# A change to a kernel

A Trainium2 kernel in Tile for eight cores. Each change is traced through the code before it is run; then its result is given, and at the end why.

## The inputs

From the reference program:

~~~python
D_MODEL = 1024
BATCH = 1
SEQ = 1024
DEPTH = 1
CHUNK = 64
HEAD_DIM = 64
D_MIX = D_MODEL
ROPE_THETA = 10000.0
NORM_EPS = 1e-6
SUBLN_EPS = 1e-5
NEG_INF = -1e30
SWA_WIDTH = D_MIX // 2
SWA_HEADS = SWA_WIDTH // HEAD_DIM
SWA_KV_HEADS = 2
SWA_GROUP = SWA_HEADS // SWA_KV_HEADS
SWA_WINDOW = 128
SWA_WINDOW_CHUNKS = SWA_WINDOW // CHUNK
DIFF_WIDTH = D_MIX - SWA_WIDTH
DIFF_HEADS = DIFF_WIDTH // (2 * HEAD_DIM)
Q_BLOCK = 128
Q_A = SWA_HEADS * HEAD_DIM
K_A = SWA_KV_HEADS * HEAD_DIM
V_A = SWA_KV_HEADS * HEAD_DIM
G_A = SWA_WIDTH
Q_B = DIFF_HEADS * 2 * HEAD_DIM
K_B = DIFF_HEADS * 2 * HEAD_DIM
V_B = DIFF_HEADS * 2 * HEAD_DIM
G_B = DIFF_WIDTH
IN_COLS = [Q_A, K_A, V_A, G_A, Q_B, K_B, V_B, G_B]
SPLITS = [int(v) for v in np.cumsum(IN_COLS)[:-1]]
D_IN = int(sum(IN_COLS))
kernel_name = "hymba_swa_sink_diffattn_gated_trunk"
_drawn_inputs = setup_float32
def setup_float32(seed: int = 0) -> dict:
    key = jax.random.key(0)
    ks = jax.random.split(key, 12)
    f32 = jnp.float32
    x = jax.random.normal(ks[0], (BATCH, SEQ, D_MODEL), f32)
    norm_w = 1.0 + 0.02 * jax.random.normal(ks[1], (DEPTH, D_MODEL), f32)
    w_in = jax.random.normal(ks[2], (DEPTH, D_MODEL, D_IN), f32) * D_MODEL ** -0.5
    sinks = 0.5 * jax.random.normal(ks[3], (DEPTH, SWA_HEADS), f32)
    lambda_q1 = 0.1 * jax.random.normal(ks[4], (DEPTH, HEAD_DIM), f32)
    lambda_k1 = 0.1 * jax.random.normal(ks[5], (DEPTH, HEAD_DIM), f32)
    lambda_q2 = 0.1 * jax.random.normal(ks[6], (DEPTH, HEAD_DIM), f32)
    lambda_k2 = 0.1 * jax.random.normal(ks[7], (DEPTH, HEAD_DIM), f32)
    subln_w = 1.0 + 0.02 * jax.random.normal(ks[8], (DEPTH, 2 * HEAD_DIM), f32)
    w_o = jax.random.normal(ks[9], (DEPTH, D_MIX, D_MODEL), f32) * D_MIX ** -0.5
    final_norm_w = 1.0 + 0.02 * jax.random.normal(ks[10], (D_MODEL,), f32)
    return {"x": x, "norm_w": norm_w, "w_in": w_in, "sinks": sinks,
            "lambda_q1": lambda_q1, "lambda_k1": lambda_k1,
            "lambda_q2": lambda_q2, "lambda_k2": lambda_k2,
            "subln_w": subln_w, "w_o": w_o, "final_norm_w": final_norm_w}
def setup_float32(seed=0):
    import zlib
    import numpy as np
    out = dict(_drawn_inputs(seed))
    spreads = {}
    factors = {'norm_w': 3.843,
     'sinks': 64.0,
     'lambda_k1': 5.688,
     'lambda_q2': 6.038,
     'subln_w': 25.096,
     'final_norm_w': 8.493}
    for name, (base, spread) in spreads.items():
        noise = np.random.default_rng([zlib.crc32(name.encode()), seed]).standard_normal(out[name].shape)
        drawn = base * np.exp(spread * noise) if base else spread * noise
        out[name] = __import__('jax').numpy.asarray(drawn.astype(out[name].dtype))
    for name, factor in factors.items():
        out[name] = (out[name] * factor).astype(out[name].dtype)
    return out
def setup_inputs():
    return {k: jnp.asarray(v).astype(jnp.bfloat16) for k, v in setup_float32(0).items()}
~~~

## The kernel

This version passes the check below. Lines that stand in the diff are not repeated here, as marked.

~~~python
import numpy as np
import ml_dtypes
from concourse import mybir
import concourse.bass as bass
from concourse.libnrt import get_dma_mask_from_physical, logical_to_physical_core_id
F32 = mybir.dt.float32
BF = mybir.dt.bfloat16
AF = mybir.ActivationFunctionType
ALU = mybir.AluOpType
AX = mybir.AxisListType
POOL = mybir.EngineType.Pool
G8 = [list(range(8))]
D, S = 1024, 1024
QK, VB, QA, KVA, GG = 0, 512, 768, 1024, 1152
WC = 1664
def input_shard_spec():
    return {"x": (None, ("core_b", "hbm"), None)}
def _rope_table():
    pos = np.arange(S, dtype=np.float32)
    inv = (1.0 / (np.float32(10000.0) ** (np.arange(0, 64, 2, dtype=np.float32) / np.float32(64)))).astype(np.float32)
    f = pos[:, None] * inv[None, :]
    return np.concatenate([np.cos(f), np.sin(f)], axis=1).astype(np.float32)
def _consts():
    eye = np.eye(128, dtype=np.float32)
    mk = np.zeros((128, 128), np.float32)
    mk[:64, 64:] = -1e30
    return np.concatenate([eye, -eye, mk, mk.T], axis=1).astype(ml_dtypes.bfloat16)
def _halo_mask():
    m = np.zeros((8, 2, 128), np.float32)
    m[0, :, 64:] = -1e30
    m[4, :, 64:] = -1e30
    return m.reshape(8, 256).astype(ml_dtypes.bfloat16)
def kernel(tc, ins, outs):
    nc = tc.nc
    x, w, wo, out = ins["x"][0], ins["w_in"][0], ins["w_o"][0], outs[0][0]
    rope_d = nc.inline_tensor(_rope_table(), name="rope_tab")
    const_d = nc.inline_tensor(_consts(), name="const_tab")
    hmask_d = nc.inline_tensor(_halo_mask(), name="hmask_tab")
    with tc.sbuf_pool(name="sb", bufs=1) as sb, tc.sbuf_pool(name="wk", bufs=3) as wk, \
            tc.psum_pool(name="ps", bufs=1) as ps:
        def T(shape, dt, name):
            return sb.tile(shape, dt, name=name)
# ... lines 43 to 55 stand in the diff
            def arms():
                for arm in tc.SwitchCoreId(engines=[POOL], n=128):
                    me, base = arm.logical % 8, arm.logical - arm.logical % 8
                    ph = [logical_to_physical_core_id(base + r, arm.node_id_4) for r in range(8)]
                    def send(r, dst, src, s):
                        mask = get_dma_mask_from_physical(ph[me], ph[r])
                        cc.remote_dma(dst, src, remote_sem=s, local_sem=sem[16], pid=ph[r] % 8, routing_id=arm.pa.rid,
                                      dma_engine_mask=mask)
                        sent[arm.logical] += bin(mask).count("1")
                    cur[0] = arm.logical
                    yield me, me % 4, me // 4, send
            ld = nc.sync.dma_start
            xo = [T([128, D], BF, f"xo{f}") for f in range(2)]
            for f in range(2):
                ld(out=xo[f][:], in_=x[f * 128:(f + 1) * 128, :])
            cst = T([128, 512], BF, "cst")
            nw8 = T([8, 128], BF, "nw8")
            nc.scalar.dma_start(out=nw8[:], in_=ins["norm_w"][0].rearrange("(k p) -> k p", p=128))
            nc.scalar.dma_start(out=cst[:], in_=const_d[:, :])
            ident, nident, mqk, mkq = (cst[:, j * 128:(j + 1) * 128] for j in range(4))
            pid = nc.sync.partition_id()
            ra = pid % 4
            cb = pid // 4
            wt = T([128, 8, WC], BF, "wt")
            def wload(dst, n, src, k0, k1):
                return ld(out=wt[:, k0:k1, dst:dst + n], in_=w[k0 * 128:k1 * 128, src].rearrange("(k p) c -> p k c", p=128))
            for k in range(0, 8, 4):
                wload(QK, 256, bass.ds(cb * 256 + 1280, 256), k, k + 4)
                wload(QK + 256, 256, bass.ds(cb * 256 + 1792, 256), k, k + 4)
                if k == 0:
                    rp = T([128, 2, 64], F32, "rp")
                    ld(out=rp[:], in_=rope_d[bass.ds(ra * 256, 256), :].rearrange("(f p) c -> p f c", f=2))
            wload(VB, 256, bass.ds(cb * 256 + 2304, 256), 0, 8)
            wload(QA, 256, bass.ds(cb * 256, 256), 0, 8)
            wload(KVA, 64, bass.ds(cb * 64 + 512, 64), 0, 8)
            wload(KVA + 64, 64, bass.ds(cb * 64 + 640, 64), 0, 8)
            hmask = T([1, 256], BF, "hmask")
# ... lines 93 to 116 stand in the diff
            nc.gpsimd.memset(mhalf[:], -0.5)
            ones = T([1, 64], BF, "ones")
# ... lines 119 to 128 stand in the diff
            def rsq(a, n):
                nc.gpsimd.tensor_tensor(out=a, in0=a, in1=mhalf[:, 0:n], op=ALU.pow)
            def warmup(n):
                p = bank("warmp")
                for _ in range(n):
                    nc.tensor.matmul(p[:], lhsT=warm[:, 0:128], rhs=warm[:], start=True, stop=True)
            warmup(7)
            nwp = bank("nwp", [128, 8], BF)
            nc.tensor.transpose(nwp[:], nw8[:], ident[0:8, 0:8])
            nwT = T([128, 8], F32, "nwT")
            nc.vector.tensor_copy(out=nwT[:], in_=nwp[:])
            hT = [T([128, 8, 128], BF, f"hT{f}") for f in range(2)]
            r_o, r2, rt_o = [], [], []
            for f in range(2):
                ss = T([128, 1], F32, f"ss{f}")
                r = T([128, 1], F32, f"r{f}")
                junk = wk.tile([128, D], BF, name="junk")
                nc.scalar.activation(out=junk[:], in_=xo[f][:], func=AF.Square, accum_out=ss[:])
                nc.gpsimd.tensor_scalar(out=r[:], in0=ss[:], scalar1=1.0 / D, scalar2=1e-6, op0=ALU.mult, op1=ALU.add)
                rsq(r[:], 1)
                r_o.append(r)
                tp = bank(f"xT{f}", [128, 8, 128], BF, "s")
                for k in range(8):
                    nc.tensor.transpose(tp[:, k, :], xo[f][:, k * 128:(k + 1) * 128], ident)
                for c in range(2):
                    nc.vector.tensor_tensor(out=hT[f][:, 4 * c:4 * c + 4], in0=tp[:, 4 * c:4 * c + 4, :],
                                            in1=nwT[:, 4 * c:4 * c + 4].unsqueeze(2).to_broadcast([128, 4, 128]), op=ALU.mult)
            warmup(3)
            for f in range(2):
                t = T([128, 96], F32, f"rt{f}")
                nc.vector.tensor_scalar(out=t[:, 0:64], in0=rp[:, f, :], scalar1=r_o[f][:], scalar2=None, op0=ALU.mult)
                nc.vector.tensor_scalar(out=t[:, 64:96], in0=rp[:, f, 32:64], scalar1=r_o[f][:], scalar2=-1.0, op0=ALU.mult, op1=ALU.mult)
                rt_o.append(t)
            def rope(p, nh, t):
                pv = p.rearrange("p (h z d) -> p h z d", h=nh, z=2)
                A = wk.tile([128, 8, 2, 32], F32, name="ropeA")
                B = wk.tile([128, 8, 2, 32], F32, name="ropeB")
                nc.vector.tensor_tensor(out=A[:, 0:nh], in0=pv, in1=t[:, 0:32].unsqueeze(1).unsqueeze(1).to_broadcast([128, nh, 2, 32]), op=ALU.mult)
                for z in range(2):
                    s3 = (t[:, 64:96] if z == 0 else t[:, 32:64]).unsqueeze(1).to_broadcast([128, nh, 32])
                    nc.vector.tensor_tensor(out=B[:, 0:nh, z, :], in0=pv[:, :, 1 - z, :], in1=s3, op=ALU.mult)
                return A[:].rearrange("p h z d -> p h (z d)"), B[:].rearrange("p h z d -> p h (z d)")
            def proj(out_, f, c0, n, ks=range(8)):
                for k in ks:
                    nc.tensor.matmul(out_, lhsT=hT[f][:, k, :], rhs=wt[:, k, c0:c0 + n], start=(k == 0), stop=(k == 7))
            for f in range(2):
                t = T([128, 2], F32, f"r2_{f}")
# ... lines 176 to 184 stand in the diff
                    proj(pqk[f][:], f, QK, 512, ks)
            pv_ = [bank(f"pv{f}", [128, 256]) for f in range(2)]
            for f in range(2):
                proj(pv_[f][:], f, VB, 256)
            qf = [T([128, 4, 64], F32, f"qf{f}") for f in range(2)]
            for f in range(2):
                A, B = rope(pqk[f][:], 8, rt_o[f])
                qh, ql, kh = (a2q[f][:, :, c:c + 64] for c in (0, 64, 128))
# ... lines 193 to 198 stand in the diff
                        send(4 * b + j, qk_r[f][:, a, :], a2q[f][:, j, :], sem[f])
                cc.wait_inc(sem[f], 64, acquire=[qk_r[f][:]])
                if f == 0:
                    for g in range(2):
                        nc.scalar.activation(out=a2v[:, :, g, 0:128], in_=pv_[g][:].rearrange("p (h d) -> p h d", h=2), func=AF.Copy, scale=r_o[g][:])
            for me, a, b, send in arms():
# ... lines 205 to 210 stand in the diff
            nc.gpsimd.tensor_copy(out=sk32[:], in_=sinks[:])
            nc.gpsimd.tensor_scalar(out=sk8[:], in0=sinks[:], scalar1=8.0, scalar2=None, op0=ALU.mult)
            qa = [T([128, 4, 64], BF, f"qa{f}") for f in range(2)]
            def swa_proj(f):
                pq = bank(f"pqa{f}", [128, 384])
                proj(pq[:], f, QA, 384)
                A, B = rope(pq[:, 0:320], 5, rt_o[f])
                nc.gpsimd.tensor_tensor(out=kvn[f][:, 0:64], in0=A[:, 4], in1=B[:, 4], op=ALU.add)
                nc.scalar.activation(out=kvn[f][:, 64:128], in_=pq[:, 320:384], func=AF.Copy, scale=r_o[f][:])
                if f == 1:
                    for me, a, b, send in arms():
                        send(4 * b + (a + 1) % 4, kvc[0][64:128, :], kvn[1][64:128, :], sem[3])
                    cc.wait_inc(sem[3], 16, acquire=[kvc[0][64:128, :]])
                else:
                    nc.gpsimd.tensor_copy(out=kvc[1][64:128, :], in_=kvn[0][64:128, :])
                nc.gpsimd.tensor_copy(out=kvc[f][0:64, :], in_=kvn[f][0:64, :])
                nc.gpsimd.tensor_tensor(out=qa[f][:], in0=A[:, 0:4], in1=B[:, 0:4], op=ALU.add)
            qkaT = [T([128, 4, 128], BF, f"qkaT{f}") for f in range(2)]
            def swa_tr(f):
                tq = bank(f"tqa{f}", [128, 4, 128], BF)
                for j in range(2):
                    nc.tensor.transpose(tq[:, j, :], qa[f][:, 2 * j:2 * j + 2, :].rearrange("p z d -> p (z d)"), ident)
                for j, t in enumerate((kvc[f], kvn[f])):
                    for z in range(2):
                        nc.tensor.transpose(tq[z * 64:(z + 1) * 64, 2 + j, :], t[:, 0:64], ident)
                nc.scalar.copy(out=qkaT[f][:], in_=tq[:])
            sw = {}
            def swa_scores(f):
                qkT = qkaT[f]
                m4 = T([128, 4], F32, f"m4{f}")
                nb = T([128, 4], F32, f"nb{f}")
                es = T([128, 4], F32, f"es{f}")
                pa = T([128, 4, 128], BF, f"pa{f}")
                sz = [bank(f"sa{f}{z}", [128, 2, 128]) for z in range(2)]
                if f == 0:
                    for z in range(2):
                        nc.tensor.matmul(sz[z][0:64].rearrange("p a b -> p (a b)"), lhsT=ones[:], rhs=hmask[:], start=True, stop=False)
                for c in range(2):
                    for j in range(2):
                        for z in range(2):
                            pr = slice(z * 64, z * 64 + 64)
                            masked = f == 0 and c == 0
                            nc.tensor.matmul(sz[z][c * 64:(c + 1) * 64, j, :], lhsT=qkT[pr, j, c * 64:(c + 1) * 64],
                                             rhs=qkT[pr, 2 + c, :], start=not masked, stop=(not masked or j == 1))
                for z in range(2):
                    nc.vector.reduce_max(out=m4[:].rearrange("p (j z) -> p z j", z=2)[:, z], in_=sz[z][:], axis=AX.X)
                nc.vector.tensor_tensor(out=m4[:], in0=m4[:], in1=sk8[:], op=ALU.max)
                nc.vector.tensor_scalar(out=nb[:], in0=m4[:], scalar1=-0.125, scalar2=None, op0=ALU.mult)
                nc.gpsimd.tensor_tensor(out=es[:], in0=sk32[:], in1=nb[:], op=ALU.add)
                for h in range(4):
                    nc.scalar.activation(out=pa[:, h, :], in_=sz[h % 2][:, h // 2, :], func=AF.Exp, scale=0.125, bias=nb[:, h:h + 1])
# ... lines 262 to 278 stand in the diff
                tp = bank(f"tpa{f}", [128, 4, 128], BF)
                for h in range(4):
                    nc.tensor.transpose(tp[:, h, :], pa[:, h, :], ident)
                paT = T([128, 4, 128], BF, f"paT{f}")
                nc.scalar.copy(out=paT[:], in_=tp[:])
                oas[f] = paT
            def swa_out2(f):
                pa, es = sw[f]
                paT = oas[f]
                oa = bank(f"oa{f}", [128, 4, 65])
                for h in range(4):
                    for c in range(2):
                        nc.tensor.matmul(oa[c * 64:(c + 1) * 64, h, :], lhsT=paT[:, h, c * 64:(c + 1) * 64],
                                         rhs=(kvc, kvn)[c][f][:, 64:129], start=True, stop=True)
                rs = wk.tile([128, 4], F32, name="rs")
                nc.vector.tensor_tensor(out=rs[:], in0=oa[:, :, 64], in1=es[:], op=ALU.add)
                nc.vector.reciprocal(out=rs[:], in_=rs[:])
# ... lines 296 to 306 stand in the diff
                nc.gpsimd.tensor_tensor(out=lp[:], in0=lamt[:, 0:2, :], in1=lamt[:, 2:4, :], op=ALU.mult)
                ls = T([128, 2], F32, "ls")
                nc.vector.reduce_sum(out=ls[:], in_=lp[:], axis=AX.X)
                nc.scalar.activation(out=ls[:], in_=ls[:], func=AF.Exp)
                nc.gpsimd.tensor_tensor(out=nlam[:], in0=ls[:, 1:2], in1=ls[:, 0:1], op=ALU.subtract)
                nc.gpsimd.tensor_scalar(out=nlam[:], in0=nlam[:], scalar1=-0.2, scalar2=None, op0=ALU.add)
            qT = [T([128, 4, 128], BF, f"qT{f}") for f in range(2)]
            kT = T([128, 4, 2, 128], BF, "kT")
            def qkt(f):
                tq = bank(f"tq{f}", [128, 4, 128], BF)
                tk = bank(f"tk{f}", [128, 4, 128], BF)
# ... lines 318 to 345 stand in the diff
                mrow = bank("mrow", [128, 128])
                nc.tensor.matmul(mrow[:], lhsT=mx[:].to_broadcast([128, 128]), rhs=nident, start=True, stop=True)
                nc.vector.tensor_copy(out=qT[i % 2][64:65, i // 2, :], in_=mrow[64:65, :])
            def stB(i):
                pt = wk.tile([128, 8, 128], BF, name="pt")
                for c in range(0, i + 1, 4):
                    m = min(4, i + 1 - c)
                    st = bank("st", tag="st")
                    for j in range(c, c + m):
                        o = st[:, (j - c) * 128:(j - c + 1) * 128]
                        nc.tensor.matmul(o, lhsT=kT[:, j // 2, j % 2, :], rhs=qT[i % 2][:, i // 2, :], start=True, stop=(j != i))
                        if j == i:
                            nc.tensor.matmul(o, lhsT=mqk, rhs=ident, start=False, stop=True)
                    nc.scalar.activation(out=pt[:, c:c + m, :].rearrange("p a b -> p (a b)"), in_=st[:, 0:m * 128], func=AF.Exp, scale=0.125)
                st_[i] = pt
            def stC(i):
                pt = st_[i]
                ov = bank("ov", [128, 130])
# ... lines 364 to 484 stand in the diff
~~~

## The check

Each version is built for the chip and then run in the instruction-level simulator with its race detector on. The run must end, and the outputs must be finite and agree with the reference within bounds. A version can fail by a data race, a semaphore race, a deadlock, NaN or inf, wrong values, a read of memory that it has not written, or a refusal by the build. The simulator fills memory that was never written with NaN and refuses most reads of bytes that still belong to an earlier tile. Tile gives a tile its slot at its first write; tiles of one tag take their slots in the order in which the code first writes them, while other ready work may be reordered; a deadlock over slots is found when the kernel is built.

## Change 1, to the kernel above

~~~diff
--- before.py
+++ after.py
@@ -43,13 +43,14 @@
         BUFS = {"s": 2, "st": 2, "mm": 4}
         def bank(name, shape=None, dt=F32, tag="mm"):
             return ps.tile(shape or [128, 512], dt, name=name, tag=tag, bufs=BUFS[tag])
-        qk_r = [T([128, 4, 192], BF, f"qk_r{f}") for f in range(2)]
+        qk_r = [T([128, 4, 256], BF, f"qk_r{f}") for f in range(2)]
         v_r = T([128, 4, 2, 130], BF, "v_r")
         kvc = [T([128, 130], BF, f"kvc{f}") for f in range(2)]
-        pm = [T([128, 512], BF, f"pm{f}") for f in range(2)]
-        ob = [T([128, 4, 128], BF, f"ob{f}") for f in range(2)]
-        ev = [T([128, 2, 512], BF, f"ev{i}") for i in range(8)]
-        shared = [t[:] for t in qk_r + [v_r, kvc[0]] + pm + ob + ev]
+        pm = [T([128, 256], BF, f"pm{p}") for p in range(4)]
+        xr = [T([128, 256], BF, f"xr{p}") for p in range(4)]
+        ob = [T([128, 2, 128], BF, f"ob{p}") for p in range(4)]
+        ev = [T([128, 8, 256], BF, f"ev{p}") for p in range(4)]
+        shared = [t[:] for t in qk_r + [v_r, kvc[0]] + pm + xr + ob + ev]
         with tc.collective(replica_groups=G8, shared_outs=shared, sems=17) as cc, tc.manual_schedule():
             sem = list(cc.sems)
             sent, cur = [0] * 128, [0]
@@ -93,24 +94,21 @@
             ld(out=hmask[:], in_=hmask_d[bass.ds(pid, 1), :])
             sinks = T([128, 4], BF, "sinks")
             ld(out=sinks[:], in_=ins["sinks"][0:1, bass.ds(cb * 4, 4)].partition_broadcast(128))
+            wload(GG, 256, bass.ds(cb * 256 + 768, 256), 0, 8)
             wot = T([128, 8, 1024], BF, "wot")
             subw = T([128, 128], BF, "subw")
             lamt = T([128, 4, 64], BF, "lamt")
-            xres = T([128, 2, 512], BF, "xres")
-            fnw = T([128, 512], BF, "fnw")
+            fnw = T([128, 256], BF, "fnw")
             def late_loads(after):
-                g = wload(GG, 256, bass.ds(cb * 256 + 768, 256), 0, 8)
+                g = wload(GG + 256, 256, bass.ds(cb * 256 + 2816, 256), 0, 8)
                 tc.add_manual_dep(g.ins, after.ins.name, mybir.DependencyInfo(mybir.DependencyClass.Sync, mybir.DependencyReason.DATA), reason="exchange first")
-                wload(GG + 256, 256, bass.ds(cb * 256 + 2816, 256), 0, 8)
                 ld(out=subw[:], in_=ins["subln_w"][0:1, :].partition_broadcast(128))
                 for j, nm in enumerate(["lambda_q1", "lambda_q2", "lambda_k1", "lambda_k2"]):
                     ld(out=lamt[:, j, :], in_=ins[nm][0:1, :].partition_broadcast(128))
                 ld(out=wot[:, 0:4, :], in_=wo[0:512, :].rearrange("(k p) c -> p k c", p=128))
-                for h in range(2):
-                    ld(out=xres[h * 64:(h + 1) * 64, :, :], in_=x.rearrange("(f q) c -> q f c", f=2)[bass.ds(cb * 64, 64), :, h * 512:(h + 1) * 512])
                 ld(out=wot[:, 4:8, :], in_=wo[512:1024, :].rearrange("(k p) c -> p k c", p=128))
-                for h in range(2):
-                    ld(out=fnw[h * 64:(h + 1) * 64, :], in_=ins["final_norm_w"][:].unsqueeze(0)[:, h * 512:(h + 1) * 512].partition_broadcast(64))
+                for q in range(4):
+                    ld(out=fnw[q * 32:(q + 1) * 32, :], in_=ins["final_norm_w"][:].unsqueeze(0)[:, q * 256:(q + 1) * 256].partition_broadcast(32))
             warm = T([128, 512], BF, "warm")
             nc.vector.memset(warm[:], 0.0)
             mhalf = T([128, 4], F32, "mhalf")
@@ -119,10 +117,11 @@
             nc.gpsimd.memset(ones[:], 1.0)
             a2v = T([128, 2, 2, 130], BF, "a2v")
             nc.gpsimd.memset(a2v[:, :, :, 128:130], 1.0)
-            a2q = [T([128, 4, 192], BF, f"a2q{f}") for f in range(2)]
+            a2q = [T([128, 4, 256], BF, f"a2q{f}") for f in range(2)]
             kvn = [T([128, 130], BF, f"kvn{f}") for f in range(2)]
             for f in range(2):
                 nc.gpsimd.memset(a2q[f][:, :, 64:65], 0.0)
+                nc.gpsimd.memset(a2q[f][:, :, 192:193], 1.0)
                 nc.gpsimd.memset(kvn[f][:, 128:130], 1.0)
             for t in ev:
                 nc.gpsimd.memset(t[:].rearrange("p b c -> p (b c)").bitcast(F32), 0.0)
@@ -176,9 +175,11 @@
                 nc.gpsimd.tensor_scalar(out=t[:, 0:1], in0=r_o[f][:], scalar1=0.5, scalar2=None, op0=ALU.mult)
                 nc.gpsimd.tensor_scalar(out=t[:, 1:2], in0=r_o[f][:], scalar1=0.4, scalar2=None, op0=ALU.mult)
                 r2.append(t)
-            m2 = T([128, 128], F32, "m2")
+            m2 = T([128, 4, 32], F32, "m2")
+            mt = [wk.tile([128, 32], F32, name="m2t") for _ in range(2)]
             for c in range(2):
-                nc.gpsimd.tensor_tensor(out=m2[:, c * 64:(c + 1) * 64], in0=ident[:, 0:64], in1=ident[:, 64:128], op=ALU.add)
+                nc.gpsimd.tensor_tensor(out=mt[c][:], in0=ident[:, c * 64:c * 64 + 32], in1=ident[:, c * 64 + 32:c * 64 + 64], op=ALU.add)
+            nc.gpsimd.tensor_tensor(out=m2[:], in0=mt[0][:].unsqueeze(1).to_broadcast([128, 4, 32]), in1=mt[1][:].unsqueeze(1).to_broadcast([128, 4, 32]), op=ALU.add)
             pqk = [bank(f"pqk{f}", tag="st") for f in range(2)]
             for ks in (range(0, 4), range(4, 8)):
                 for f in range(2):
@@ -193,6 +194,7 @@
                 nc.vector.tensor_tensor(out=qf[f][:], in0=A[:, 0:4], in1=B[:, 0:4], op=ALU.add)
                 nc.gpsimd.tensor_tensor(out=kh, in0=A[:, 4:8], in1=B[:, 4:8], op=ALU.add)
                 nc.scalar.copy(out=qh, in_=qf[f][:])
+                nc.scalar.copy(out=a2q[f][:, :, 193:256], in_=a2q[f][:, :, 129:192])
                 last = (nc.gpsimd if f == 0 else nc.vector).tensor_tensor(out=ql[:, :, 1:64], in0=qf[f][:, :, 1:64], in1=qh[:, :, 1:64], op=ALU.subtract)
                 for me, a, b, send in arms():
                     for j in range(4):
@@ -205,6 +207,10 @@
                 for j in range(4):
                     send(4 * b + j, v_r[:, a, :, :], a2v[:, j // 2, :, :], sem[2])
             cc.wait_inc(sem[2], 64, acquire=[v_r[:]])
+            for me, a, b, send in arms():
+                for r in range(8):
+                    for q in (2 * b, 2 * b + 1):
+                        send(r, xr[a][q * 32:(q + 1) * 32, :], xo[r // 4][(r % 4) * 32:(r % 4) * 32 + 32, q * 256:(q + 1) * 256], sem[4 + a])
             late_loads(last)
             sk32 = T([128, 4], F32, "sk32")
             sk8 = T([128, 4], F32, "sk8")
@@ -262,17 +268,15 @@
                 nc.scalar.activation(out=es[:], in_=es[:], func=AF.Exp)
                 sw[f] = (pa, es)
             us = [T([128, 512], F32, f"u{f}") for f in range(2)]
-            pmo = [T([128, 512], BF, f"pmo{f}") for f in range(2)]
+            pmo = [T([128, 2, 256], BF, f"pmo{f}") for f in range(2)]
             def gates(f):
                 pg = bank(f"pg{f}")
                 proj(pg[:], f, GG, 512)
                 th = wk.tile([128, 512], F32, name="th")
                 nc.scalar.activation(out=th[:], in_=pg[:], func=AF.Tanh, scale=r2[f][:, 0:1])
                 nc.vector.scalar_tensor_tensor(out=us[f][:], in0=th[:], scalar=1.0, in1=pg[:], op0=ALU.add, op1=ALU.mult)
-                ub = us[f][:, 256:512]
-                nc.gpsimd.tensor_scalar(out=ub, in0=ub, scalar1=r2[f][:, 1:2], scalar2=None, op0=ALU.mult)
-                nc.gpsimd.tensor_tensor(out=pmo[f][:, 256:512].rearrange("p (h d) -> p h d", h=2), in0=ub.rearrange("p (h d) -> p h d", h=2),
-                                        in1=subw[:].unsqueeze(1).to_broadcast([128, 2, 128]), op=ALU.mult)
+                nc.gpsimd.scalar_tensor_tensor(out=pmo[f][:, :, 128:256], in0=us[f][:, 256:512].rearrange("p (h d) -> p h d", h=2), scalar=r2[f][:, 1:2],
+                                               in1=subw[:].unsqueeze(1).to_broadcast([128, 2, 128]), op0=ALU.mult, op1=ALU.mult)
             oas = {}
             def swa_out1(f):
                 pa, es = sw[f]
@@ -296,11 +300,16 @@
                 nc.vector.tensor_scalar(out=rs[:], in0=rs[:], scalar1=r2[f][:, 0:1], scalar2=None, op0=ALU.mult)
                 uv = us[f][:, 0:256].rearrange("p (h d) -> p h d", h=4)
                 nc.gpsimd.tensor_tensor(out=uv, in0=uv, in1=rs[:].unsqueeze(2).to_broadcast([128, 4, 64]), op=ALU.mult)
-                nc.vector.tensor_tensor(out=pmo[f][:, 0:256].rearrange("p (h d) -> p h d", h=4), in0=oa[:, :, 0:64], in1=uv, op=ALU.mult)
+                nc.vector.tensor_tensor(out=pmo[f][:, :, 0:128].rearrange("p z (h d) -> p z h d", h=2), in0=oa[:].rearrange("p (z h) d -> p z h d", z=2)[:, :, :, 0:64],
+                                        in1=us[f][:, 0:256].rearrange("p (z h d) -> p z h d", z=2, h=2), op=ALU.mult)
                 for me, a, b, send in arms():
-                    for bb in range(2):
-                        send(a + 4 * bb, pm[f][b * 64:(b + 1) * 64, :], pmo[f][bb * 64:(bb + 1) * 64, :], sem[4 + f])
-                cc.wait_inc(sem[4 + f], 24, acquire=[pm[f][:]])
+                    for k in range(4):
+                        for z in range(2):
+                            g = 2 * b + z
+                            send(4 * f + k, pm[a][g * 32:(g + 1) * 32, :], pmo[f][k * 32:(k + 1) * 32, z, :], sem[4 + a])
+            def pm_recv():
+                for p in range(4):
+                    cc.wait_inc(sem[4 + p], 96, acquire=[pm[p][:], xr[p][:]])
             nlam = T([128, 1], F32, "nlam")
             def lam():
                 lp = T([128, 2, 64], F32, "lp")
@@ -318,28 +327,25 @@
                 for i in range(4):
                     nc.tensor.transpose(tq[:, i, :], qk_r[f][:, i, 0:128], ident)
                 for i in range(4):
-                    for z in range(2):
-                        nc.tensor.transpose(tk[z * 64:(z + 1) * 64, i, :], qk_r[f][:, i, 128:192], ident)
+                    nc.tensor.transpose(tk[:, i, :], qk_r[f][:, i, 128:256], ident)
                 nc.vector.tensor_copy(out=qT[f][:], in_=tq[:])
                 nc.scalar.copy(out=kT[:, :, f, :], in_=tk[:])
-                nc.vector.memset(kT[64:65, :, f, :], 1.0)
             kTf = kT[:].rearrange("p a f b -> p (a f b)")
             st_ = {}
+            oos = [T([128, 128], BF, f"oo{i}") for i in range(8)]
             def stA(i):
-                mx2 = wk.tile([128, 2], F32, name="mx2")
+                mx = wk.tile([128, 1], BF, name="mx")
                 n = (i + 1) * 128
+                mx2 = wk.tile([128, 2], F32, name="mx2") if n > 512 else None
                 for c in range(0, n, 512):
                     e = min(n, c + 512)
                     s_ = bank("sc", tag="s")
                     nc.tensor.matmul(s_[:, 0:e - c], lhsT=qT[i % 2][:, i // 2, :], rhs=kTf[:, c:e], start=True, stop=(e != n))
                     if e == n:
                         nc.tensor.matmul(s_[:, n - 128 - c:n - c], lhsT=mkq, rhs=ident, start=False, stop=True)
-                    nc.vector.reduce_max(out=mx2[:, c // 512:c // 512 + 1], in_=s_[:, 0:e - c], axis=AX.X)
-                mx = wk.tile([128, 1], BF, name="mx")
+                    nc.vector.reduce_max(out=mx2[:, c // 512:c // 512 + 1] if n > 512 else mx[:], in_=s_[:, 0:e - c], axis=AX.X)
                 if n > 512:
                     nc.vector.tensor_tensor(out=mx[:], in0=mx2[:, 0:1], in1=mx2[:, 1:2], op=ALU.max)
-                else:
-                    nc.vector.tensor_copy(out=mx[:], in_=mx2[:, 0:1])
                 st_[i] = mx
             def stM(i):
                 mx = st_[i]
@@ -364,121 +370,102 @@
                 for j in range(i + 1):
                     nc.tensor.matmul(ov[:, 0:129], lhsT=pt[:, j, :], rhs=v_r[:, j // 2, j % 2, 0:129], start=(j == 0), stop=(j == i))
                 rc = wk.tile([128, 1], F32, name="rc")
-                oo = T([128, 128], BF, f"oo{i}")
+                oo = oos[i]
                 nc.vector.reciprocal(out=rc[:], in_=ov[:, 128:129])
-                nc.vector.tensor_scalar(out=oo[:], in0=ov[:, 0:128], scalar1=rc[:], scalar2=None, op0=ALU.mult)
-                f = i % 2
+                nc.scalar.activation(out=oo[:], in_=ov[:, 0:128], func=AF.Copy, scale=rc[:])
+                p = i // 2
                 for me, a, b, send in arms():
-                    for bb in range(2):
-                        send(i // 2 + 4 * bb, ob[f][b * 64:(b + 1) * 64, a, :], oo[bb * 64:(bb + 1) * 64, :], sem[6 + f])
-            def o_recv(f):
-                cc.wait_inc(sem[6 + f], 4 * 16 + 4 * 8, acquire=[ob[f][:]])
-            y_, mT_ = {}, {}
-            def ymm(f, js, last):
-                y, mT = y_[f], mT_[f]
-                for j in js:
-                    for b in range(2):
-                        for h in range(2):
-                            nc.tensor.matmul(y[h * 64:(h + 1) * 64, :], lhsT=mT[:, j, b * 64:(b + 1) * 64],
-                                             rhs=wot[:, (j // 2) * 4 + b * 2 + j % 2, h * 512:(h + 1) * 512],
-                                             start=False, stop=(last and j == js[-1] and b == 1))
-            def fin1a(f):
-                tm = bank(f"tma{f}", [128, 2, 128], BF)
-                mT = mT_[f] = T([128, 4, 128], BF, f"mT{f}")
-                for j in range(2):
-                    nc.tensor.transpose(tm[:, j, :], pm[f][:, j * 128:(j + 1) * 128], ident)
-                nc.scalar.copy(out=mT[:, 0:2, :], in_=tm[:])
-            def fin1b(f):
-                y = y_[f] = bank(f"y{f}")
-                nc.tensor.matmul(y[:], lhsT=ident, rhs=xres[:, f, :], start=True, stop=False)
-                ymm(f, [0, 1], False)
-            dd = {}
-            def fin2a(f):
-                obv = ob[f][:].rearrange("p (h t) d -> p h t d", t=2)
-                df = T([128, 2, 128], F32, f"df{f}")
-                s2 = T([128, 2], F32, f"s2{f}")
-                nc.vector.scalar_tensor_tensor(out=df[:], in0=obv[:, :, 1, :], scalar=nlam[:], in1=obv[:, :, 0, :], op0=ALU.mult, op1=ALU.add)
-                for h in range(2):
-                    junk = wk.tile([128, 128], BF, name="junk4")
-                    nc.scalar.activation(out=junk[:], in_=df[:, h, :], func=AF.Square, accum_out=s2[:, h:h + 1])
+                    g = 2 * b + a // 2
+                    for k in range(4):
+                        send((i % 2) * 4 + k, ob[p][g * 32:(g + 1) * 32, a % 2, :], oo[k * 32:(k + 1) * 32, :], sem[8 + p])
+                if i % 2 == 0:
+                    cc.wait_inc(sem[8 + p], 4 * 16 + 4 * 8, acquire=[ob[p][:]])
+            y_, mT_, dd = {}, {}, {}
+            yos = [T([128, 256], BF, f"yo{p}") for p in range(4)]
+            def ymm(p, j, last):
+                for g in range(4):
+                    for q in range(4):
+                        nc.tensor.matmul(y_[p][q * 32:(q + 1) * 32, :], lhsT=mT_[p][:, j, g * 32:(g + 1) * 32],
+                                         rhs=wot[:, 4 * j + g, q * 256:(q + 1) * 256], start=False, stop=(last and g == 3))
+            def fin1a(p):
+                tm = bank(f"tma{p}", [128, 128], BF)
+                mT_[p] = T([128, 2, 128], BF, f"mT{p}")
+                nc.tensor.transpose(tm[:], pm[p][:, 0:128], ident)
+                nc.scalar.copy(out=mT_[p][:, 0, :], in_=tm[:])
+            def fin1b(p):
+                y_[p] = bank(f"y{p}", [128, 256], tag="s")
+                nc.tensor.matmul(y_[p][:], lhsT=ident, rhs=xr[p][:], start=True, stop=False)
+                ymm(p, 0, False)
+            def fin2a(p):
+                df = T([128, 128], F32, f"df{p}")
+                s2 = T([128, 1], F32, f"s2{p}")
+                nc.vector.scalar_tensor_tensor(out=df[:], in0=ob[p][:, 1, :], scalar=nlam[:], in1=ob[p][:, 0, :], op0=ALU.mult, op1=ALU.add)
+                junk = wk.tile([128, 128], BF, name="junk4")
+                nc.scalar.activation(out=junk[:], in_=df[:], func=AF.Square, accum_out=s2[:])
                 nc.gpsimd.tensor_scalar(out=s2[:], in0=s2[:], scalar1=1.0 / 128, scalar2=1e-5, op0=ALU.mult, op1=ALU.add)
-                rsq(s2[:], 2)
-                dd[f] = df, s2
-            def fin2b(f):
-                df, s2 = dd[f]
-                mb = T([128, 2, 128], BF, f"mb{f}")
-                for h in range(2):
-                    nc.vector.scalar_tensor_tensor(out=mb[:, h, :], in0=df[:, h, :], scalar=s2[:, h:h + 1],
-                                                   in1=pm[f][:, 256 + h * 128:384 + h * 128], op0=ALU.mult, op1=ALU.mult)
-                tm = bank(f"tmb{f}", [128, 2, 128], BF)
-                for j in range(2):
-                    nc.tensor.transpose(tm[:, j, :], mb[:, j, :], ident)
-                nc.scalar.copy(out=mT_[f][:, 2:4, :], in_=tm[:])
-            def fin2c(f):
-                ymm(f, [2, 3], True)
-                fs = T([128, 1], F32, f"fs{f}")
-                junk = wk.tile([128, 512], BF, name="junk5")
-                nc.scalar.activation(out=junk[:], in_=y_[f][:], func=AF.Square, accum_out=fs[:])
-                dd[f] = fs
-            def fin2d(f):
-                fp = bank(f"fp{f}", [128, 1])
-                nc.tensor.matmul(fp[:], lhsT=m2[:], rhs=dd[f][:], start=True, stop=True)
-                fr = T([128, 1], F32, f"fr{f}")
+                rsq(s2[:], 1)
+                dd[p] = df, s2
+            def fin2b(p):
+                df, s2 = dd[p]
+                mb = T([128, 128], BF, f"mb{p}")
+                nc.vector.scalar_tensor_tensor(out=mb[:], in0=df[:], scalar=s2[:], in1=pm[p][:, 128:256], op0=ALU.mult, op1=ALU.mult)
+                tm = bank(f"tmb{p}", [128, 128], BF)
+                nc.tensor.transpose(tm[:], mb[:], ident)
+                nc.scalar.copy(out=mT_[p][:, 1, :], in_=tm[:])
+            def fin2c(p):
+                ymm(p, 1, True)
+                fs = T([128, 1], F32, f"fs{p}")
+                junk = wk.tile([128, 256], BF, name="junk5")
+                nc.scalar.activation(out=junk[:], in_=y_[p][:], func=AF.Square, accum_out=fs[:])
+                dd[p] = fs
+            def fin2d(p):
+                fp = bank(f"fp{p}", [128, 1])
+                nc.tensor.matmul(fp[:], lhsT=m2[:].rearrange("p q r -> p (q r)"), rhs=dd[p][:], start=True, stop=True)
+                fr = T([128, 1], F32, f"fr{p}")
                 nc.vector.tensor_scalar(out=fr[:], in0=fp[:], scalar1=1.0 / D, scalar2=1e-6, op0=ALU.mult, op1=ALU.add)
                 rsq(fr[:], 1)
-                dd[f] = fr
-            yos = [T([128, 512], BF, f"yo{f}") for f in range(2)]
-            def fin2e(f):
-                yo = yos[f]
-                nc.vector.scalar_tensor_tensor(out=yo[:], in0=y_[f][:], scalar=dd[f][:], in1=fnw[:], op0=ALU.mult, op1=ALU.mult)
-                order = [0, 2, 4, 6] if f == 0 else [7, 5, 3, 1]
+                dd[p] = fr
+            def fin2e(p):
+                yo = yos[p]
+                nc.vector.scalar_tensor_tensor(out=yo[:], in0=y_[p][:], scalar=dd[p][:], in1=fnw[:], op0=ALU.mult, op1=ALU.mult)
                 for me, a, b, send in arms():
-                    for aa in range(4):
-                        if a == aa:
-                            send(0, ev[2 * a + f][:, b, :], yo[:], sem[8 + 2 * a + f])
-                    if f == 1:
-                        cc.wait_inc(sem[16], sent[cur[0]], acquire_for_writing=[t[:] for t in a2q + [a2v, kvn[1]] + pmo + yos], block_collective=True)
+                    send(0, ev[p][:, me, :], yo[:], sem[12 + p])
+                    if p == 0:
+                        cc.wait_inc(sem[16], sent[cur[0]], acquire_for_writing=[t[:] for t in a2q + [a2v, kvn[1]] + xo + pmo + oos + yos], block_collective=True)
                     if me == 0:
-                        for i in order:
-                            cc.wait_inc(sem[8 + i], 24, acquire=[ev[i][:]])
-                for i in order:
-                    for h in range(2):
-                        ld(out=out[i * 128:(i + 1) * 128, h * 512:(h + 1) * 512].rearrange("(b p) c -> p b c", b=2), in_=ev[i][h * 64:(h + 1) * 64])
+                        cc.wait_inc(sem[12 + p], 96, acquire=[ev[p][:]])
+                for q in range(4):
+                    ld(out=out[p * 256:(p + 1) * 256, q * 256:(q + 1) * 256].rearrange("(r s) c -> s r c", r=8), in_=ev[p][q * 32:(q + 1) * 32])
             swa_proj(1)
             swa_proj(0)
             qkt(0)
             qkt(1)
+            L = lambda f, *a: (lambda: f(*a))
             steps = {
-                0: [lambda: swa_tr(0), lambda: swa_tr(1)],
-                1: [lambda: swa_scores(0), lam],
-                2: [lambda: gates(0), lambda: swa_out1(0)],
-                3: [lambda: swa_out2(0), lambda: swa_scores(1)],
-                4: [lambda: gates(1), lambda: swa_out1(1)],
-                5: [lambda: swa_out2(1), lambda: fin1a(0)],
-                6: [lambda: fin1b(0), lambda: fin2a(0)],
-                7: [lambda: fin2b(0), lambda: fin2c(0)],
-                8: [lambda: fin2d(0), lambda: fin1a(1)],
-                9: [lambda: fin2e(0), lambda: fin1b(1)],
+                0: [L(swa_tr, 0), L(swa_tr, 1)],
+                1: [L(swa_scores, 0)],
+                2: [L(gates, 0), lam],
+                3: [L(swa_out1, 0), L(swa_scores, 1)],
+                4: [L(swa_out2, 0), L(gates, 1)],
+                5: [L(swa_out1, 1)],
+                6: [L(swa_out2, 1), pm_recv],
+                7: [L(fin2a, 3)],
+                8: [L(fin1a, 3), L(fin1a, 2), L(fin2b, 3), L(fin2a, 2), L(fin1b, 3)],
+                9: [L(fin2c, 3), L(fin2b, 2), L(fin1b, 2), L(fin1a, 1)],
+                10: [L(fin2d, 3), L(fin2c, 2), L(fin2e, 3), L(fin2a, 1), L(fin2d, 2), L(fin1a, 0), L(fin2b, 1), L(fin1b, 1),
+                     L(fin2e, 2), L(fin2c, 1), L(fin2a, 0), L(fin1b, 0), L(fin2d, 1), L(fin2b, 0), L(fin2e, 1),
+                     L(fin2c, 0), L(fin2d, 0), L(fin2e, 0)],
             }
-            seq = [0, 2, 4, 6, 7, 5, 3, 1]
-            for n in range(10):
-                if n < 8:
-                    stA(seq[n])
-                if n >= 2:
-                    stC(seq[n - 2])
+            seq = [7, 6, 5, 4, 3, 2, 1, 0]
+            stA(seq[0])
+            for n in range(11):
                 if 0 <= n - 1 < 8:
                     stM(seq[n - 1])
-                for g in steps[n][:1]:
+                if 0 <= n - 2 < 8:
+                    stB(seq[n - 2])
+                if n + 1 < 8:
+                    stA(seq[n + 1])
+                if n >= 3:
+                    stC(seq[n - 3])
+                for g in steps[n]:
                     g()
-                if 0 <= n - 1 < 8:
-                    stB(seq[n - 1])
-                for g in steps[n][1:]:
-                    g()
-                if n == 5:
-                    o_recv(0)
-            o_recv(1)
-            fin2a(1)
-            fin2b(1)
-            fin2c(1)
-            fin2d(1)
-            fin2e(1)
~~~

### Trace

1. Hunks in order.
- Buffers: `qk_r` goes to 256 columns; `pm`, `xr`, `ob`, `ev` become four tiles each, indexed by p; `xr` joins `shared`.
- Loads: first half of GG moves early; `xres` goes; `fnw` becomes [128, 256] in four 32-partition parts.
- `a2q` widens to 256, with column 192 set to 1.0; `ev` memsets cover four tiles.
- `m2` becomes [128, 4, 32], via two `m2t` tiles.
- A scalar copy fills `a2q` columns 193:256.
- New `xr` sends on sem[4+a].
- `gates` uses a GpSimd `scalar_tensor_tensor`; `pmo` is [128, 2, 256].
- `swa_out2` sends 32-row pieces on sem[4+a]; `pm_recv` waits 96.
- `qkt` does one full transpose and drops the memset; `stA` reduces straight into a bf16 `mx`.
- `stC` evacuates on ScalarE, sends on sem[8+p], waits 96.
- The finish is rewritten per p, `y` takes tag "s", `ev` uses sem[12+p]; a new step table runs 11 rounds.

2. Row mapping. Does every piece land where the reader expects it? Sender (a, b) holds rows a*256 onward. Receiver r takes `xo[r // 4][(r % 4) * 32:...]`, thus rows a*256 + r*32 + s, at partition q*32+s of `xr[a]`. For b=0, q is 0,1; for b=1, q is 2,3, so all 128 partitions are filled. `pmo[f]` rows k*32 go to core 4f+k, the same rows. `oo` for i=2p+f goes to `(i % 2) * 4 + k`: same rows again. The store `"(r s) c -> s r c"` with r=8 puts `ev[p][q*32+s, r]` at row p*256+r*32+s, columns q*256. Consistent.

3. Semaphore counts. The old constants (24 for a pair b=0,1; 64 for four same-b senders; 4*16+4*8 for all eight) give 16 per same-b send and 8 per cross send.
- sem[4+p]: `xr` from two senders, two sends each: 2*16+2*8=48; `pm` with z=0,1: 48. Wait is 96, the whole total, so no partial mixture can meet it early; the one wait acquires both tiles.
- sem[8+p]: a receiver gets one send from each of eight cores per p (only the i whose parity is r//4): 64+32=96. The wait comes at even i, after both i=2p+1 and i=2p have been sent (seq is 7, 6, ..., 0).
- sem[12+p]: eight senders to core 0: 96.
- Highest index is 16, the local one; 17 exist. Per-core local count: qk 128, v 64, kv 16, xr 192, pm 192, ob 384, ev 64 or 32; the code sums it in `sent`, and p==0 is the last `fin2e`, after every send. Closed.

4. Can Pool waits block across cores? Every core runs the same order. The `pm_recv` wait in round 6 follows `swa_out2(0)` (round 4) and `swa_out2(1)` (round 6). The wait for `ob[3]` is in round 4 with stC(6), whose sends precede it. Core 0 alone waits for `ev[3]` inside `fin2e(3)` in round 10; stC(0), core 0's last ob send, is earlier in that round (n-3=7), so no peer needs anything further from core 0 before sending `ev[3]`. No cycle.

5. Row 64 of `kT`. With the memset gone, who writes the ones? `nc.gpsimd.memset(a2q[f][:, :, 192:193], 1.0)` sends a 1 in column 192; transposing `128:256` puts column 192 at partition 64. Columns 193:256 repeat 129:192, so partitions 65..127 hold k[1:]. The query's column 64 is 0.0 until `stM` writes the negated maximum into row 64. `stA(i)` thus adds 0*1, and `stB(i)` adds -max. The copy's source is `kh`, written by GpSimd just before it; it is an ordinary tile dependency. All 256 columns are written before the send. Closed.

6. Pipeline slots in the `wk` pool (3). Item t: stA at n=t-1 (t=0 before the loop), stM at n=t+1, stB at t+2, stC at t+3. In round n, `stM(seq[n-1])` precedes `stA(seq[n+1])`, so live `mx` are those of n and n+1 plus at most the one just read: three. `pt` lives one round. `st_[i]` holds mx until stB replaces it. First trip: i=7, n=1024, two banks, `mx2` made. i=3: n=512, `mx2` None, direct reduce into `mx`. Last: i=0, n=128. Consistent.

7. PSUM. Tags total 2+2+4=8 banks. Tag "s": last `sc` is in round 6; y3 in round 8, y2 in round 9. y1 in round 10 follows `fin2e(3)`, the last reader of y3; y0 follows `fin2e(2)`. So each reuse waits for earlier code only. In "mm", tma, tmb, fp, ov are each read right after writing. No slot cycle.

8. Accumulation in `y`. The identity matmul with `start=True` covers [128, 256]: it clears the bits of all four quadrants and sets them. Then each `ymm` matmul writes 32 partitions at q*32 with `start=False` and adds. The Trainium skill's PSUM page states that bits go per quadrant and column, so all four q add onto the residual. K is 128 throughout, so there is one row tile; different column tiles may share a bank. Starts 0/32/64/96 are legal column positions. `wot[:, 4*j+g]`: SWA columns of g=2b+z are heads 4b+2z and 4b+2z+1, rows 128g; diff head g is row block 4+g. Correct.

9. `m2`. `mt[0]` has ones where p<64 and p%32 equals r; `mt[1]` for the other half; the sum broadcast over q gives p%32==r for each output. fp[q*32+r] sums the four quarter rows: 1024 columns, matching 1/D.

10. Finish order. fin2b(p) needs `mT_[p]` and fin2a(p): p=3 has 2a (7), 1a, 2b, 1b (8), 2c (9), 2d, 2e (10). p=0: 1a, 2a, 1b, 2b, 2c, 2d, 2e, all in round 10 after stC(0). `dd[p]` is rebound in order. `lam` runs in round 2, before fin2a(3).

11. Operand legality. `swa_out2` views have three free dims (z, h, d), like those in `rope`. ScalarE Copy with an AP scale is used on `pv_` already. The GpSimd `scalar_tensor_tensor` has only SBUF operands: `us`, `r2`, `subw`, `pmo`, all starting at partition 0, so the PSUM ban is not touched; whether that opcode exists for GpSimd, the Trainium skill does not say. The bf16 `reduce_max` selects a value and sums nothing, so rounding equals the former copy's; whether the builder's low-precision check spares max is not printed. Both stay as residual risk.

12. Reuse of send sources. `xo`, `oos`, `pmo`, `yos` are single-slot tiles never rewritten after their send, and all are named in `acquire_for_writing`. `ev` on other cores is read by the store but memset to zero. `a2q` and `qk_r` together grow by about 2 KiB in SBUF and `xr` replaces `xres`, too little to sum.

13. Weighing: counts, mapping, slots and orders all close. The riskiest new access is the read of `xr[p]` in `fin1b`, closed by `cc.wait_inc(sem[4 + p], 96, acquire=[pm[p][:], xr[p][:]])`. What remains is a possible refusal of the GpSimd instruction or the bf16 reduce. The forecast is a pass.

Verdict before the run: it passes the check (chance of passing: 77 in 100).

### Result

The version was refused by the build.

~~~text
ValueError: I-4247: Engine Pool is invalid for TensorScalarPtr instruction. Must be DVE. A scalar_tensor_tensor runs only on the Vector engine (DVE), and the compiler refuses the program. Use nc.vector.scalar_tensor_tensor
~~~

## Trying a fix

Step 11 left open whether GpSimd has `scalar_tensor_tensor`; I-4247 answers no: Pool is invalid for TensorScalarPtr, which must be DVE. The offender is `gates`' added `nc.gpsimd.scalar_tensor_tensor`, the only printed GpSimd call of that operation. Moving it to `nc.vector` keeps the fusion, unlike restoring two GpSimd instructions.

~~~diff
--- before.py
+++ after.py
@@ -276,5 +276,5 @@
                 nc.scalar.activation(out=th[:], in_=pg[:], func=AF.Tanh, scale=r2[f][:, 0:1])
                 nc.vector.scalar_tensor_tensor(out=us[f][:], in0=th[:], scalar=1.0, in1=pg[:], op0=ALU.add, op1=ALU.mult)
-                nc.gpsimd.scalar_tensor_tensor(out=pmo[f][:, :, 128:256], in0=us[f][:, 256:512].rearrange("p (h d) -> p h d", h=2), scalar=r2[f][:, 1:2],
+                nc.vector.scalar_tensor_tensor(out=pmo[f][:, :, 128:256], in0=us[f][:, 256:512].rearrange("p (h d) -> p h d", h=2), scalar=r2[f][:, 1:2],
                                                in1=subw[:].unsqueeze(1).to_broadcast([128, 2, 128]), op0=ALU.mult, op1=ALU.mult)
             oas = {}
~~~

The vector engine accepts this instruction, and its SBUF operands `us`, `r2`, `subw` and `pmo` all start at partition 0. No count, buffer or value changes. The vector queue now waits for the `subw` load, which `late_loads` issues earlier and which depends on nothing later, so no cycle arises. A refusal of the bf16 `reduce_max` or another fault hidden by the early stop remains possible, but a pass is likelier. Chance of passing: 76 in 100.

The patched version passed the check.

The run confirms that the GpSimd opcode was the only fault the check saw; the patched version was not run on a chip. The patch cures the fault for the check and keeps the change's single fused instruction. It gives up the product's place on Pool: the work, and its wait for `subw`, now stand in the vector engine's queue. The bf16 `reduce_max`, left open in the forecast, was accepted. No other printed place needs mending.

## Why change 1 failed

The rule that decides the case comes from the build's message: a `scalar_tensor_tensor` runs only on the Vector engine. Before the change the same product was made on Pool by two instructions, `nc.gpsimd.tensor_scalar` with `r2[f][:, 1:2]` and `nc.gpsimd.tensor_tensor` with `subw`, and the build accepted both there.

On a chip. The build refuses this version, so no program exists and nothing reaches a chip.

The trace in hindsight. Step 11 reached the right line and then let it go. It checked memory and start partitions of the Pool `scalar_tensor_tensor`, but left the legality of the instruction on its engine as residual risk. Step 13 still forecast a pass.

The printed code gave a warning, not proof: every retained `scalar_tensor_tensor` is on `nc.vector`, while the removed Pool code used two separate instructions. Knowledge of the builder's rule would have settled it.

Step 3's local counts hold. With its weights (16 same-b, 8 cross), qk is eight same-b sends (128), v 64, kv 16; `xr` is 8\*16+8\*8=192 and `pmo` 192. For `oo`, `send((i % 2) * 4 + k, ...)` makes four sends per i, all to one b: 4\*4\*16+4\*4\*8=384.

Step 4 starts from a false premise, though its finding of no cycle stands. In this kernel a `cc.wait_inc` without `block_collective=True` itself executes nothing and holds no engine; this core's later uses of the buffers in `acquire=` wait for the count. Of the waits printed, only the one on `sem[16]` runs as a Pool wait.

The other suspicion of step 11, the bf16 `reduce_max`, stands in the patched version too, which passed, so it was no fault for the check.

To carry over. When a change fuses two GpSimd operations into a `scalar_tensor_tensor`, check that the instruction itself is allowed on that engine, not only that its operands are in SBUF: the message allows it on the Vector engine alone.
